# A change to a kernel

A Trainium2 kernel in Tile. Each change is traced through the code before it is run; then its result is given, and at the end why.

## The inputs

From the reference program:

~~~python
D_MODEL = 1024
BATCH = 1
SEQ = 256
DEPTH = 2
HEAD_DIM = 64
NSA_HEADS = 8
NSA_KV_HEADS = 2
NSA_GROUP = NSA_HEADS // NSA_KV_HEADS
RET_HEADS = 8
CMP_BLOCK = 32
CMP_STRIDE = 16
CMP_HIDDEN = 256
SEL_BLOCK = 64
N_SELECT = 16
N_LOCAL_SEL = 2
WINDOW = 512
Q_BLOCK = 128
RET_CHUNK = 128
D_FF = 3584
N_EXPERTS = 8
TOP_K = 2
PLE_DIM = 256
EPS = 1e-6
NEG_INF = -1e30
BIG = 1e9
N_DENSE = (DEPTH + 1) // 2
N_MOE = DEPTH // 2
NSA_Q_COLS = NSA_HEADS * HEAD_DIM
NSA_KV_COLS = NSA_KV_HEADS * HEAD_DIM
NSA_GATE_COLS = 3 * NSA_HEADS
RET_COLS = RET_HEADS * HEAD_DIM
SPLIT_SIZES = (NSA_Q_COLS,) + (NSA_KV_COLS,) * 6 + (NSA_GATE_COLS,) + (RET_COLS,) * 4
IN_COLS = NSA_Q_COLS + 6 * NSA_KV_COLS + NSA_GATE_COLS + 4 * RET_COLS
MIX_WIDTH = NSA_Q_COLS + RET_COLS
kernel_name = "hybrid_nsa_retention_moe_ple"
_drawn_inputs = setup_inputs
def setup_inputs(seed: int = 0) -> dict:
    key = jax.random.key(seed)
    k = jax.random.split(key, 21)
    nrm = lambda kk, shape, scale: jax.random.normal(kk, shape, jnp.float32) * scale
    gain = lambda kk, shape: 1.0 + 0.01 * jax.random.normal(kk, shape, jnp.float32)
    return {
        "x": nrm(k[0], (BATCH, SEQ, D_MODEL), 1.0),
        "p": nrm(k[1], (DEPTH, BATCH, SEQ, PLE_DIM), 1.0),
        "w_in": nrm(k[2], (DEPTH, D_MODEL, IN_COLS), D_MODEL ** -0.5),
        "w_out": nrm(k[3], (DEPTH, MIX_WIDTH, D_MODEL), MIX_WIDTH ** -0.5),
        "g_mix": gain(k[4], (DEPTH, D_MODEL)),
        "g_ffn": gain(k[5], (DEPTH, D_MODEL)),
        "g_ple": gain(k[6], (DEPTH, D_MODEL)),
        "g_final": gain(k[7], (D_MODEL,)),
        "cmp_pos": nrm(k[8], (DEPTH, 2, CMP_BLOCK, HEAD_DIM), 0.1),
        "cmp_w1": nrm(k[9], (DEPTH, 2, CMP_BLOCK, HEAD_DIM, CMP_HIDDEN), (CMP_BLOCK * HEAD_DIM) ** -0.5),
        "cmp_w2": nrm(k[10], (DEPTH, 2, CMP_HIDDEN, HEAD_DIM), CMP_HIDDEN ** -0.5),
        "ret_gn": gain(k[11], (DEPTH, RET_COLS)),
        "ffn_gate": nrm(k[12], (N_DENSE, D_MODEL, D_FF), D_MODEL ** -0.5),
        "ffn_up": nrm(k[13], (N_DENSE, D_MODEL, D_FF), D_MODEL ** -0.5),
        "ffn_down": nrm(k[14], (N_DENSE, D_FF, D_MODEL), D_FF ** -0.5),
        "moe_router": nrm(k[15], (N_MOE, D_MODEL, N_EXPERTS), D_MODEL ** -0.5),
        "moe_gate": nrm(k[16], (N_MOE, N_EXPERTS, D_MODEL, D_FF), D_MODEL ** -0.5),
        "moe_up": nrm(k[17], (N_MOE, N_EXPERTS, D_MODEL, D_FF), D_MODEL ** -0.5),
        "moe_down": nrm(k[18], (N_MOE, N_EXPERTS, D_FF, D_MODEL), D_FF ** -0.5),
        "ple_proj": nrm(k[19], (DEPTH, PLE_DIM, D_MODEL), PLE_DIM ** -0.5),
        "ple_gate": nrm(k[20], (DEPTH, D_MODEL, D_MODEL), D_MODEL ** -0.5),
    }
def setup_inputs(seed=0):
    import zlib
    import numpy as np
    out = dict(_drawn_inputs(seed))
    spreads = {}
    factors = {'g_ple': 200.0, 'g_final': 188.901, 'ret_gn': 10.033, 'g_ffn': 5.103, 'cmp_pos': 3.239}
    for name, (base, spread) in spreads.items():
        noise = np.random.default_rng([zlib.crc32(name.encode()), seed]).standard_normal(out[name].shape)
        drawn = base * np.exp(spread * noise) if base else spread * noise
        out[name] = __import__('jax').numpy.asarray(drawn.astype(out[name].dtype))
    for name, factor in factors.items():
        out[name] = (out[name] * factor).astype(out[name].dtype)
    return out
~~~

## The kernel

This version passes the check below. Parts that the changes do not touch are left out, as marked.

~~~python
from contextlib import ExitStack
import numpy as np
import concourse.bass as bass
import concourse.tile as tile
from concourse import mybir
from concourse._compat import with_exitstack
F32 = mybir.dt.float32
F32R = mybir.dt.float32r
I32 = mybir.dt.int32
AF = mybir.ActivationFunctionType
ALU = mybir.AluOpType
AX = mybir.AxisListType
S, D, FF, NE, PLE = 256, 1024, 3584, 8, 256
DEPTH = 2
KC = D // 128
NT = S // 128
FCH = FF // 512
# ... lines 18 to 24 stand in the diff
    c = {}
    c["ident"] = np.eye(128, dtype=np.float32)
    p = np.arange(128)[:, None]
    k = np.arange(256)[None, :]
    dist = (128 + p - k).astype(np.float64)
# ... lines 30 to 62 left out
    c["tri"] = (np.arange(128)[:, None] < np.arange(128)[None, :]).astype(np.float32)
    c["slots"] = np.broadcast_to(np.arange(128, dtype=np.float32)[None], (128, 128)).copy()
    e = np.arange(8)
    c["tie"] = np.broadcast_to((e[None, :] < e[:, None]).astype(np.float32).reshape(1, 64), (128, 64)).copy()
    names = ("ident", "qscale", "slopes", "cdist", "cmask", "comb", "vmask", "dist", "tri", "slots", "tie")
    small = {n: c.pop(n) for n in names}
    c["pack"] = np.concatenate([small[n] for n in names], axis=1)
    at, o = {}, 0
    for n in names:
        at[n] = (o, o + small[n].shape[1])
# ... lines 73 to 75 left out
def trunk(ctx: ExitStack, tc: tile.TileContext, a, cst, at, out, stop=None):
# ... lines 77 to 79 left out
    base = ctx.enter_context(tc.tile_pool(name="base", bufs=1))
    rawp = ctx.enter_context(tc.tile_pool(name="rawp", bufs=RAWS))
    hip = ctx.enter_context(tc.tile_pool(name="hip", bufs=PARTS))
    lop = ctx.enter_context(tc.tile_pool(name="lop", bufs=PARTS))
    nrm = ctx.enter_context(tc.tile_pool(name="nrm", bufs=1))
    small = ctx.enter_context(tc.tile_pool(name="small", bufs=2))
    psw = ctx.enter_context(tc.tile_pool(name="psw", bufs=4, space=bass.MemoryType.PSUM))
    psa = ctx.enter_context(tc.tile_pool(name="psa", bufs=4, space=bass.MemoryType.PSUM))
    def bank(n=512):
        w = psw.tile([128, 512], F32, name="w")
        return w
# ... lines 91 to 93 left out
    h = base.tile([128, NT, D], F32, name="h")
    pack = base.tile([128, cst["pack"].shape[1]], F32, name="pack")
    K = {n: pack[:, o0:o1] for n, (o0, o1) in at.items()}
    ident = K["ident"]
# ... lines 98 to 103 stand in the diff
        N.gains()
        for n in range(2):
            N.half(0, n)
    def rest_in(N):
        nc.sync.dma_start(h[:, 1], a["x"][0, 128:256, :])
        for n in range(2):
            N.half(1, n)
        nc.sync.dma_start(pack[:, 128:], cst["pack"][:, 128:])
        rows = nrm.tile([128, 128], F32, name="junk")
        nc.vector.memset(rows, 0.0)
        nc.scalar.dma_start(rows[0:8], a["ret_gn"].rearrange("i (c p) -> (i c) p", p=128))
        nc.scalar.dma_start(rows[8:72], a["cmp_pos"].rearrange("i k (j a) d -> (i k j) (a d)", a=2))
        return rows
    def transpose_rows(rows):
# ... lines 118 to 123 stand in the diff
        v = raw[:, :n].rearrange("p (a b) -> p a b", b=shape[1])
        nc.sync.dma_start(v, src)
        return raw, v
    def split(raw, shape, step=1):
        n = shape[0] * shape[1]
        hi = hip.tile([128, 2048], F32R, name="hi")
        lo = lop.tile([128, 2048], F32R, name="lo")
        for j in range(2 // step):
            c = slice(j * step * n // 2, (j + 1) * step * n // 2)
            nc.scalar.copy(hi[:, c], raw[:, c])
            nc.vector.tensor_tensor(lo[:, c], raw[:, c], hi[:, c].bitcast(F32), op=ALU.subtract)
        return tuple(x[:, :n].rearrange("p (a b) -> p a b", b=shape[1]) for x in (hi, lo))
    def weights(src, shape, pool=rawp, step=1):
        raw, _ = load(src, shape, pool)
        return split(raw, shape, step)
    def part(w, kk, cols=slice(None)):
        return pair(w, slice(None), kk, cols)
# ... lines 141 to 148 left out
    def pair(x, *ix):
        return x[0].__getitem__(ix), x[1].__getitem__(ix)
    def rsqrt(v, n):
# ... lines 152 to 155 left out
        nc.vector.tensor_scalar(x, v, EPS, None, op0=ALU.add)
        nc.vector.tensor_scalar(it, x.bitcast(I32), 1, None, op0=ALU.arith_shift_right)
        nc.vector.tensor_scalar(y.bitcast(I32), it, -1.0, float(0x5f3759df), op0=ALU.mult, op1=ALU.add)
        for _ in range(3):
            nc.vector.tensor_tensor(w, y, y, op=ALU.mult)
            nc.vector.scalar_tensor_tensor(w, w, -0.5, x, op0=ALU.mult, op1=ALU.mult)
            nc.vector.scalar_tensor_tensor(y, w, 1.5, y, op0=ALU.add, op1=ALU.mult)
        return y
    class Norm:
        def __init__(self, src):
            self.src = src
            self.g = nrm.tile([128, D], F32, name="gb")
            self.x = None
            self.ss = small.tile([128, NT, 2], F32, name="ss")
# ... lines 170 to 181 stand in the diff
            self.lo = nrm.tile([128, KC, S], F32R, name="xlo")
            return self.hi, self.lo
        def tile(self, t):
            q = slice(t * 128, (t + 1) * 128)
            for b in range(KC // 4):
                p = bank()
                for j in range(4):
                    k = 4 * b + j
                    nc.tensor.transpose(p[:, j * 128:(j + 1) * 128], self.x[:, t, k * 128:(k + 1) * 128], ident)
                pv = p.rearrange("p (k s) -> p k s", k=4)
                ks = slice(4 * b, 4 * b + 4)
                nc.scalar.copy(self.hi[:, ks, q], pv)
                nc.vector.tensor_tensor(self.lo[:, ks, q], pv, self.hi[:, ks, q].bitcast(F32), op=ALU.subtract)
        def factors(self, t, times=()):
            x, y, w, v = (small.tile([128, 1], F32, name="r1_" + c) for c in "xywv")
            it = small.tile([128, 1], I32, name="r1_i")
            ss = self.ss[:, t]
            nc.vector.scalar_tensor_tensor(x, ss[:, 0:1], EPS, ss[:, 1:2], op0=ALU.add, op1=ALU.add)
            nc.vector.tensor_scalar(it, x.bitcast(I32), 1, None, op0=ALU.arith_shift_right)
            nc.vector.tensor_scalar(y.bitcast(I32), it, -1.0, float(0x5f3759df), op0=ALU.mult, op1=ALU.add)
            nc.vector.scalar_tensor_tensor(w, y, y, x, op0=ALU.mult, op1=ALU.mult)
            nc.vector.scalar_tensor_tensor(y, w, -3.0, y, op0=ALU.add, op1=ALU.mult)
            nc.vector.scalar_tensor_tensor(w, y, y, x, op0=ALU.mult, op1=ALU.mult)
            nc.vector.scalar_tensor_tensor(v, w, -40.0 / 3.0, w, op0=ALU.add, op1=ALU.mult)
            nc.vector.scalar_tensor_tensor(y, v, 80.0, y, op0=ALU.add, op1=ALU.mult)
            r = small.tile([128, 1 + len(times)], F32, name=f"r{t}")
            for j, c in enumerate((1.0,) + tuple(times)):
                nc.vector.tensor_scalar(r[:, j:j + 1], y, c * -3.0 / 256.0, None, op0=ALU.mult)
            return [r[:, j:j + 1] for j in range(1 + len(times))]
    def along(rs):
        p = bank()
        for t in range(NT):
            d = small.tile([128, 128], F32, name="diag")
            nc.vector.tensor_scalar(d, ident, rs[t], None, op0=ALU.mult)
            nc.tensor.matmul(p[:, t * 128:(t + 1) * 128], ones, d, start=True, stop=True)
        R = nrm.tile([128, S], F32, name="R")
        nc.vector.tensor_copy(R, p[:, 0:S])
        return R
    def to_pair(pool, src, shape, name, bufs=None):
        hi = pool.tile(shape, F32R, name=name + "h", bufs=bufs)
        lo = pool.tile(shape, F32R, name=name + "l", bufs=bufs)
        nc.scalar.copy(hi, src)
        nc.vector.tensor_tensor(lo, src, hi.bitcast(F32), op=ALU.subtract)
        return hi, lo
    def accumulate(src, nk, lhs, finish, early=None, loaded=()):
        po = [[acc(), acc()] for t in range(NT)]
        nu = nk // 2
        def one(t, n, u, kk, w):
            k = 2 * u + kk
            mm3(po[t][n], lhs(k, t), part(w, kk, slice(n * 512, (n + 1) * 512)),
                start=(k == 0), stop=(k == nk - 1))
        held = []
        for u in range(nu):
            w = split(loaded[u], (2, 1024)) if u < len(loaded) else weights(src(u), (2, 1024))
# ... lines 236 to 253 left out
    def residual(N, rs=None):
        def finish(t, n, p):
            hs = h[:, t, n * 512:(n + 1) * 512]
# ... lines 257 to 262 left out
    def mixer(i, pool, N, after, between, then):
        x = N.begin()
        N.tile(0)
# ... lines 266 to 285 left out
        for t in range(NT):
            o = bank()
            proj(w, [(o, slice(0, 512), t, True)])
            if t == 0:
                between()
                N.tile(1)
# ... lines 292 to 332 left out
        for kv in range(2):
# ... lines 334 to 344 left out
            nc.scalar.copy(b, pu[:, 0:256])
            us.append(b)
        w = cols(1536, 280)
        pv = [acc(), acc()]
        jobs = [(pv[t][:, 0:280], slice(0, 280), t, True) for t in range(NT)]
        proj(w, jobs, (0,))
        pt = bank()
        for kv in range(2):
            for c in range(2):
                o = (kv * 2 + c) * 32
                nc.tensor.matmul(pt[:, o:o + 32], us[kv][:, c * 128:(c + 1) * 128], K["comb"], start=True, stop=True)
# ... lines 356 to 360 left out
        for t in range(NT):
            nc.vector.tensor_scalar(vsw[:, t].rearrange("p b c -> p (b c)"), pv[t][:, 0:256], rs[t], None, op0=ALU.mult)
            nc.scalar.activation(gates[:, t], pv[t][:, 256:280], AF.Exp, scale=f[t][1])
        nc.vector.tensor_scalar(gates, gates, 1.0, None, op0=ALU.add)
        nc.vector.reciprocal(gates, gates)
        gv = gates.rearrange("p t (b g r) -> p t b r g", b=3, g=2)
        pc = bank()
# ... lines 368 to 377 left out
        pvr = bank()
        hr = pool.tile([128, 2, 4, 32], F32, name="hr")
        nc.vector.tensor_copy(hr, hid[:, 1, :, None, :].to_broadcast([128, 2, 4, 32]))
        for c in range(2):
            nc.tensor.matmul(pvr[:, 0:64], hr[:, c].rearrange("p r n -> p (r n)"), w2[:, 1, c, :],
                             start=(c == 0), stop=(c == 1))
# ... lines 384 to 390 stand in the diff
                nc.tensor.matmul(ps[:, t * 128 + c * 32:t * 128 + c * 32 + 32], qT[:, c, t * 128:(t + 1) * 128],
                                 kcz, start=True, stop=True)
        lc = pool.tile([128, NT, 4, 2, 16], F32, name="hr")
        for t in range(NT):
            nc.vector.tensor_tensor(lc[:, t].rearrange("p c g n -> p (c g) n"),
                                    ps[:, t * 128:(t + 1) * 128].rearrange("p (h n) -> p h n", n=16),
                                    K["cdist"][:, None, t * 16:(t + 1) * 16].to_broadcast([128, 8, 16]), op=ALU.add)
        mc = pool.tile([128, 16], F32, name="mc")
        lcv = lc.rearrange("p t c g n -> p (t c g) n")
        nc.vector.tensor_tensor(lcv, lcv, K["slopes"][:, :, None].to_broadcast([128, 16, 16]), op=ALU.mult)
        nc.vector.tensor_reduce(mc, lcv, axis=AX.X, op=ALU.min)
        nc.vector.tensor_tensor(lcv, lcv, mc[:, :, None].to_broadcast([128, 16, 16]), op=ALU.subtract)
        nc.scalar.activation(lcv, lcv, AF.Exp, scale=-1.0)
        cm = K["cmask"].rearrange("p (t n) -> p t n", n=16)
# ... lines 405 to 408 left out
        nc.vector.tensor_reduce(sc, lcv, axis=AX.X, op=ALU.add)
# ... lines 410 to 415 left out
        for t in range(NT):
            nk = 128 * (t + 1)
            po = acc()
            pov = po.rearrange("p (c q) -> p c q", c=4)
            for bi, br in enumerate((2, 1)):
                for g in range(2):
                    P = pool.tile([128, 4, nk], F32, name="P", bufs=3)
                    mn = small.tile([128, 4], F32, name="mn")
                    sm = small.tile([128, 4], F32, name="sm")
                    for c2 in range(2):
# ... lines 426 to 431 left out
                        for j in range(2):
                            c = 2 * c2 + j
                            nc.vector.tensor_tensor_reduce(P[:, c], plv[:, j], K["dist"][:, 256 - nk:256], slope(g, c),
                                                           3e38, ALU.add, ALU.min, mn[:, c:c + 1])
                            nc.scalar.activation(P[:, c], P[:, c], AF.Exp, bias=mn[:, c:c + 1], scale=-1.0,
                                                 accum_out=sm[:, c:c + 1])
                    nc.vector.tensor_scalar(sm, sm, 1e-30, None, op0=ALU.max)
                    nc.vector.reciprocal(sm, sm)
                    nc.vector.tensor_tensor(sm, sm, gv[:, t, br, :, g], op=ALU.mult)
                    for c in range(4):
                        nc.vector.tensor_scalar(P[:, c], P[:, c], sm[:, c:c + 1], None, op0=ALU.mult)
                    for kc in range(t + 1):
                        pp = acc()
                        for c in range(4):
                            nc.tensor.transpose(pp[:, c * 128:(c + 1) * 128], P[:, c, kc * 128:(kc + 1) * 128], ident)
                        pT = pool.tile([128, 512], F32, name="pT", bufs=2)
                        if (g + kc) % 2:
                            nc.vector.tensor_copy(pT, pp)
                        else:
                            nc.scalar.copy(pT, pp)
                        nc.tensor.matmul(po[g * 64:(g + 1) * 64, :], vsw[:, kc, br - 1, g * 64:(g + 1) * 64], pT,
                                         start=(bi == 0 and kc == 0), stop=False, tile_position=(0, 64 * g),
                                         skip_group_check=True)
            if t == 0:
# ... lines 456 to 469 stand in the diff
                    for c in range(4)])
        qrT = pool.tile([128, 4, S], F32, name="qrT")
        for c2 in range(2):
            nc.scalar.copy(qrT[:, 2 * c2:2 * c2 + 2].rearrange("p c s -> p (c s)"), wb[c2])
        wk = cols(2328, 512)
        wb = [bank(), bank()]
        proj_t(wk, [(wb[c // 2][:, (c % 2) * 256:(c % 2 + 1) * 256], slice(c * 128, (c + 1) * 128), c % 2 == 0)
                    for c in range(4)])
        krT = nrm.tile([128, 4, S], F32, name="gb")
        for c2 in range(2):
            nc.scalar.copy(krT[:, 2 * c2:2 * c2 + 2].rearrange("p c s -> p (c s)"), wb[c2])
        wg_ = cols(2840, 512)
        wb = [bank(), bank()]
        jobs = [(wb[t], slice(0, 512), t, True) for t in range(2)]
        proj(wg_, jobs, (0,))
        proj(wg_, jobs, (1,), qk)
        sg = pool.tile([128, NT, 512], F32, name="qT")
        for t in range(NT):
            th = pool.tile([128, 512], F32, name="th")
            nc.scalar.activation(th, wb[t], AF.Tanh, scale=f[t][2])
            nc.vector.scalar_tensor_tensor(sg[:, t], th, 1.0, wb[t], op0=ALU.add, op1=ALU.mult)
        dec = nrm.tile([128, 2048], F32, name="xn")
# ... lines 492 to 513 left out
        for t in range(NT):
            p = acc()
            for hd in range(8):
                c, s = hd // 2, hd % 2
                e = slice(hd * 64, hd * 64 + 64)
# ... lines 519 to 523 left out
            nc.vector.tensor_reduce(mu, pw, axis=AX.X, op=ALU.add)
            nc.vector.tensor_scalar(mu, mu, 1.0 / 64, None, op0=ALU.mult)
            ce = cens[:, t]
            nc.vector.tensor_tensor(ce, pw, mu[:, :, None].to_broadcast([128, 8, 64]), op=ALU.subtract)
            sq = pool.tile([128, 8, 64], F32, name="th")
            nc.scalar.activation(sq, ce, AF.Square, scale=f[t][3])
            nc.vector.tensor_reduce(var[:, t], sq, axis=AX.X, op=ALU.add)
            cen.append(ce)
# ... lines 532 to 538 stand in the diff
        for t in range(NT):
            ce = cen[t]
            ri = rsqrt(var[:, t], 8)
            nc.vector.tensor_scalar(ri, ri, rs[t], f[t][2], op0=ALU.mult, op1=ALU.mult)
            nc.vector.tensor_tensor(ce, ce, ri[:, :, None].to_broadcast([128, 8, 64]), op=ALU.mult)
            cf = ce.rearrange("p h e -> p (h e)")
            nc.vector.tensor_tensor(cf, cf, sg[:, t], op=ALU.mult)
            p = bank()
            for c in range(4):
                nc.tensor.transpose(p[:, c * 128:(c + 1) * 128], cf[:, c * 128:(c + 1) * 128], ident)
            pw = p.rearrange("p (c q) -> p c q", c=4)
            q = slice(t * 128, (t + 1) * 128)
            for c in range(4):
                g = gT[:, 4 * i + c:4 * i + c + 1]
                nc.scalar.activation(mr_[0][:, c, q], pw[:, c], AF.Copy, scale=g)
                nc.vector.scalar_tensor_tensor(mr_[1][:, c, q], pw[:, c], g, mr_[0][:, c, q].bitcast(F32),
                                               op0=ALU.mult, op1=ALU.subtract)
        for _ in prod:
            pass
    def dense(i, pool, keep, N, after):
        x = N.begin()
        N.tile(0)
        N.tile(1)
# ... lines 562 to 564 left out
        wd = a["ffn_down"][f].rearrange("(k p) n -> p k n", p=128)
        def up(m):
            pb = {}
            for nm, src in (("g", wg), ("u", wu)):
                pb[nm] = [bank(), bank()]
                for u in range(2):
                    w = weights(src[:, 4 * u:4 * u + 4, m * 512:(m + 1) * 512], (4, 512))
                    for c in range(4):
                        o = pb[nm][c // 2][:, (c % 2) * 256:(c % 2 + 1) * 256]
                        for kk in range(4):
                            mm3(o, part(w, kk, slice(c * 128, (c + 1) * 128)),
                                pair(x, slice(None), 4 * u + kk), start=(u == 0 and kk == 0 and c % 2 == 0),
# ... lines 577 to 579 left out
            hs = []
            for c2 in range(2):
                sg = pool.tile([128, 512], F32, name="fs", bufs=2)
                nc.vector.tensor_tensor(sg.rearrange("p (c s) -> p c s", c=2), pb["g"][c2].rearrange("p (c s) -> p c s", c=2),
                                        R[0][:, None, :].to_broadcast([128, 2, S]), op=ALU.mult)
                nc.scalar.activation(sg, sg, AF.Silu)
                pr = pool.tile([128, 512], F32, name="fp", bufs=2)
                nc.vector.tensor_tensor(pr, sg, pb["u"][c2], op=ALU.mult)
                hs.append(to_pair(pool, pr, [128, 512], "fh", bufs=4))
            return hs
        H, rs, R = {}, [], []
        def scales():
            rs.extend(N.factors(t)[0] for t in range(NT))
            R.append(along(rs))
        def lhs(k, t):
            o = (k % 2) * 256 + t * 128
            return pair(H[k // 4][(k // 2) % 2], slice(None), slice(o, o + 128))
        down = accumulate(lambda u: wd[:, 2 * u:2 * u + 2, :], 4 * FCH, lhs, residual(after(), rs))
        for m in range(FCH):
            H[m] = up(m)
            if m:
                next(down)
                next(down)
        pp = ple_proj(i, pool, keep)
# ... lines 604 to 618 stand in the diff
            for n in range(2):
                o = bank()
                for kk in range(2):
                    mm3(o, pair(pT, slice(None), slice(kk * 256 + t * 128, kk * 256 + (t + 1) * 128)),
                        part(w, kk, slice(n * 512, (n + 1) * 512)), start=(kk == 0), stop=(kk == 1))
                nc.scalar.activation(pp[:, t, n * 512:(n + 1) * 512], o, AF.Copy, scale=0.5)
        return pp
    def ple(i, pool, N, pp, after, loaded=()):
        x = N.begin()
        N.tile(0)
        nxt = after()
        rs = []
        def second():
            N.tile(1)
            rs.extend(N.factors(t, (0.5,)) for t in range(NT))
        wg = a["ple_gate"][i].rearrange("(k p) n -> p k n", p=128)
        def finish(t, n, p):
            g = pool.tile([128, 512], F32, name="pg", bufs=2)
            nc.scalar.activation(g, p, AF.Tanh, scale=rs[t][1])
            nc.vector.scalar_tensor_tensor(g, g, 1.0, pp[:, t, n * 512:(n + 1) * 512], op0=ALU.add, op1=ALU.mult)
            hs = h[:, t, n * 512:(n + 1) * 512]
            nc.vector.tensor_tensor(hs, hs, g, op=ALU.add)
            nxt.half(t, n)
# ... lines 642 to 648 stand in the diff
        rs = []
# ... lines 650 to 660 stand in the diff
        sel = pool.tile([128, NT, NE], F32R, name="sel")
        lg = pool.tile([128, NT, NE], F32, name="lg")
        lT = rp.tile([NE, S], F32, name="lT")
        tie = K["tie"].rearrange("p (e f) -> p e f", f=NE)
        plt = bank()
        for t in range(NT):
            q = slice(t * 128, (t + 1) * 128)
            xt = []
            for b in range(KC // 4):
                p = bank()
# ... lines 671 to 683 stand in the diff
            rk = rp.tile([128, NE], F32, name="rk", bufs=2)
            mine = lg[:, t, :, None].to_broadcast([128, NE, NE])
            other = lg[:, t, None, :].to_broadcast([128, NE, NE])
            nc.vector.tensor_tensor(c1, other, mine, op=ALU.is_gt)
            nc.vector.tensor_tensor(c2, other, mine, op=ALU.is_equal)
            nc.vector.tensor_tensor(c2, c2, tie, op=ALU.mult)
            nc.vector.tensor_tensor(c1, c1, c2, op=ALU.add)
            nc.vector.tensor_reduce(rk, c1, axis=AX.X, op=ALU.add)
            nc.vector.tensor_scalar(sel[:, t], rk, 1.5, None, op0=ALU.is_lt)
            pp = bank()[:, 0:NE]
            nc.tensor.matmul(pp, tri[:, 0], sel[:, t], start=True, stop=(t == 0))
            if t:
# ... lines 696 to 701 stand in the diff
        def weigh():
            gate = gates[:, :, :, 0]
            mx = pool.tile([128, NT], F32, name="mx")
            nc.vector.tensor_reduce(mx, lg, axis=AX.X, op=ALU.max)
            nc.vector.tensor_tensor(gate, lg, mx[:, :, None].to_broadcast([128, NT, NE]), op=ALU.subtract)
            nc.scalar.activation(gate, gate, AF.Exp)
            nc.vector.tensor_tensor(gate, gate, sel.bitcast(F32), op=ALU.mult)
            nc.vector.tensor_reduce(mx, gate, axis=AX.X, op=ALU.add)
            nc.vector.reciprocal(mx, mx)
            nc.vector.tensor_tensor(gate, gate, mx[:, :, None].to_broadcast([128, NT, NE]), op=ALU.mult)
            for t in range(NT):
                nc.vector.tensor_copy(gates[:, t, :, 1], rs[t].to_broadcast([128, NE]))
            ov = pool.tile([128, NT * NE], F32, name="ov")
            nc.vector.tensor_scalar(ov, pos.rearrange("p t e -> p (t e)"), CAP - 0.5, None, op0=ALU.is_gt)
            ov1 = pool.tile([128, 1], F32, name="ov1")
            nc.vector.tensor_reduce(ov1, ov, axis=AX.X, op=ALU.add)
            pov = bank()
            nc.tensor.matmul(pov[:, 0:1], ones, ov1, start=True, stop=True)
            nc.vector.tensor_copy(ovi, pov[:, 0:1])
        wg, wu = (a[n][f].rearrange("e (k p) n -> e p k n", p=128) for n in ("moe_gate", "moe_up"))
        wd = a["moe_down"][f].rearrange("e (k p) n -> e p k n", p=128)
        def experts(shift, xp, raws, nb):
            def select(e2):
                sm = xp.tile([128, NT, 2, 128], F32R, name="selm")
                for t in range(NT):
                    for j in range(2):
                        e = 2 * e2 + j
                        if shift:
                            nc.vector.tensor_scalar(sm[:, t, j], K["slots"], float(shift), pos[:, t, e:e + 1],
                                                    op0=ALU.add, op1=ALU.is_equal)
                        else:
# ... lines 733 to 746 stand in the diff
                    for t in range(NT):
                        nc.tensor.matmul(p[:, 2 * j:2 * j + 2], sm[:, t, j].bitcast(F32), gates[:, t, 2 * e2 + j],
# ... lines 749 to 754 stand in the diff
                    p = bank()
                    for kk in range(2):
                        k = 2 * k2 + kk
                        for t in range(NT):
                            nc.tensor.matmul(p[:, kk * 256:(kk + 1) * 256], src[:, t, k * 128:(k + 1) * 128],
                                             sm[:, t].rearrange("p j s -> p (j s)"), start=(t == 0), stop=(t == NT - 1))
                    pk = p.rearrange("p (k j s) -> p k j s", k=2, j=2)
                    for j in range(2):
                        dst = xg[j][v][:, 2 * k2:2 * k2 + 2]
                        nc.scalar.copy(dst, pk[:, :, j])
            def column(src, e, m, xg):
                o = bank()
                for u in range(2):
                    w = weights(src[e, :, 4 * u:4 * u + 4, m * 512:(m + 1) * 512], (4, 512), raws, 2)
                    for kk in range(4):
                        k = 4 * u + kk
                        mm3(o, pair(xg[e % 2], slice(None), k), part(w, kk), start=(k == 0), stop=(k == KC - 1))
                return o
            def turn(sg):
# ... lines 774 to 809 stand in the diff
                for k2 in range(KC // 2):
# ... lines 811 to 829 stand in the diff
                pd = [acc(), acc()]
                for m in range(FCH):
                    og = column(wg, e, m, G[3])
# ... lines 833 to 852 stand in the diff
            experts(0, xp, rawp, 2)
        def overflow():
            flag = nc.values_load(ovi[0:1, 0:1], min_val=0, max_val=128 * NT * NE)
# ... lines 856 to 861 stand in the diff
            nc.sync.dma_start(out[0, t * 128:(t + 1) * 128, :], h[:, t])
    def row(name, i):
        return a[name][i:i + 1, :]
# ... lines 865 to 870 stand in the diff
            return box[key]
        return make
    for i in range(DEPTH):
        loaded = ()
        with tc.tile_pool(name="mixp", bufs=1) as pool:
            N = box["mix"]
            mixer(i, pool, N, later("ffn", row("g_ffn", i)),
                  (lambda: rows.append(rest_in(N))) if i == 0 else lambda: None,
# ... lines 879 to 881 left out
        with ExitStack() as ctx1:
            def open_pool(name):
                return ctx1.enter_context(tc.tile_pool(name=name, bufs=1))
            if i % 2 == 0:
                keep = open_pool("keep")
# ... lines 887 to 903 stand in the diff
                later("mix", row("g_mix", i + 1) if i + 1 < DEPTH else a["g_final"]), loaded)
        if stop == f"ple{i}":
            return finish()
    N = box["mix"]
    for t in range(NT):
        r = N.factors(t)[0]
        for n in range(2):
            y = N.x[:, t, n * 512:(n + 1) * 512]
            if n:
                nc.vector.tensor_scalar(y, y, r, None, op0=ALU.mult)
            else:
                nc.scalar.activation(y, y, AF.Copy, scale=r)
            nc.sync.dma_start(out[0, t * 128:(t + 1) * 128, n * 512:(n + 1) * 512], y)
def arrays_of(inputs):
# ... lines 918 to 920 left out
    q = q.reshape(DEPTH, D, 2, 4, 64).transpose(0, 1, 3, 2, 4).reshape(DEPTH, D, 512)
    a["w_in"] = np.concatenate((vr, kw, ks, kc, vc, q, vs, vw, gl, qr, kr, gr), axis=2)
    w = a["w_out"].copy()
    w[:, :512] = a["w_out"][:, :512].reshape(DEPTH, 2, 4, 64, D).transpose(0, 2, 1, 3, 4).reshape(DEPTH, 512, D)
    a["w_out"] = w
    return a
def build(nc, a, stop=None):
# ... lines 928 to 932 left out
    cs, at = shape_constants()
    cst = {n: dram("cst_" + n, v) for n, v in cs.items()}
    out = nc.dram_tensor("out_y", (1, S, D), F32, kind="ExternalOutput").ap()
    with tile.TileContext(nc) as tc:
        trunk(tc, args, cst, at, out, stop=stop)
# ... lines 938 to 945 left out
~~~

## The check

Each version is built for the chip and then run in the instruction-level simulator with its race detector on. The run must end, and the outputs must be finite and agree with the reference within bounds. A version can fail by a data race, a semaphore race, a deadlock, NaN or inf, wrong values, a read of memory that it has not written, or a refusal by the build. The simulator fills memory that was never written with NaN and refuses most reads of bytes that still belong to an earlier tile. Tile gives a tile its slot at its first write; tiles of one tag take their slots in the order in which the code first writes them, while other ready work may be reordered; a deadlock over slots is found when the kernel is built.

## Change 1, to the kernel above

~~~diff
--- before.py
+++ after.py
@@ -18,7 +18,7 @@
 CAP = 128
 BIG = 1e30
 EPS = 1e-6
-RAWS, PARTS = 7, 3
+RAWS, PARTS = 8, 3
 def slope(g, r):
     return 2.0 ** -(g * 4 + r + 1)
 def shape_constants():
@@ -98,6 +98,8 @@
     gT = base.tile([128, 128], F32, name="gT")
     ones = base.tile([128, 128], F32, name="ones")
     nc.vector.memset(ones, 1.0)
+    tri = base.tile([128, 2, 128], F32R, name="tri")
+    rt = base.tile([128, KC, NE], F32, name="rt")
     def residual_in(N):
         nc.sync.dma_start(h[:, 0], a["x"][0, 0:128, :])
         nc.scalar.dma_start(ident, cst["pack"][:, 0:128])
@@ -118,6 +120,8 @@
         pg = bank()
         nc.tensor.transpose(pg[:, 0:128], rows, ident)
         nc.scalar.copy(gT, pg[:, 0:128])
+        nc.scalar.copy(tri[:, 0], K["tri"])
+        nc.scalar.copy(tri[:, 1], ones)
     def load(src, shape, pool=rawp):
         n = shape[0] * shape[1]
         raw = pool.tile([128, 2048], F32, name="raw")
@@ -170,12 +174,12 @@
         def gains(self):
             nc.sync.dma_start(self.g, bass.AP(tensor=self.src.tensor, offset=self.src.offset, ap=[[0, 128], [1, D]]))
             return self
-        def half(self, t, n):
+        def half(self, t, n, pool=nrm):
             if self.x is None:
                 self.x = nrm.tile([128, NT, D], F32, name="xn")
             ns = slice(n * 512, (n + 1) * 512)
             nc.vector.tensor_tensor(self.x[:, t, ns], h[:, t, ns], self.g[:, ns], op=ALU.mult)
-            junk = nrm.tile([128, 512], F32, name="junk")
+            junk = pool.tile([128, 512], F32, name="junk")
             nc.scalar.activation(junk, h[:, t, ns], AF.Square, scale=1.0 / 32.0, accum_out=self.ss[:, t, n:n + 1])
         def begin(self):
             self.hi = nrm.tile([128, KC, S], F32R, name="xhi")
@@ -384,7 +388,7 @@
         vb = pool.tile([128, 8, 64], F32, name="th")
         nc.vector.tensor_tensor(vb, pvr[:, None, 0:64].to_broadcast([128, 8, 64]),
                                 K["vmask"][:, :, None].to_broadcast([128, 8, 64]), op=ALU.mult)
-        mn_ = [pool.tile([128, 4, S], F32R, name="mn" + z) for z in "hl"]
+        mns = []
         ps = acc()
         for t in range(NT):
             for c in range(4):
@@ -456,14 +460,15 @@
                 ppt = acc()
                 for t2 in range(NT):
                     nc.tensor.transpose(ppt[:, t2 * 128:(t2 + 1) * 128], lc[:, t2].rearrange("p c g n -> p (c g n)"), ident)
-                pcT = pool.tile([128, NT, 128], F32, name="pcT")
+                pcT = pool.tile([128, NT, 128], F32, name="us0")
                 nc.scalar.copy(pcT.rearrange("p t q -> p (t q)"), ppt[:, 0:256])
             for c in range(4):
                 nc.tensor.matmul(pov[:, c], vb[:, 2 * c:2 * c + 2].rearrange("p g d -> p (g d)"), pcT[:, t],
                                  start=False, stop=(c == 3), skip_group_check=True)
-            q = slice(t * 128, (t + 1) * 128)
-            nc.scalar.copy(mn_[0][:, :, q], pov)
-            nc.vector.tensor_tensor(mn_[1][:, :, q], pov, mn_[0][:, :, q].bitcast(F32), op=ALU.subtract)
+            mn_ = [pool.tile([128, 4, 128], F32R, name=z) for z in (("kz1", "kz2") if t else ("mnh", "mnl"))]
+            nc.scalar.copy(mn_[0], pov)
+            nc.vector.tensor_tensor(mn_[1], pov, mn_[0].bitcast(F32), op=ALU.subtract)
+            mns.append(mn_)
         wq = cols(1816, 512)
         wb = [bank(), bank()]
         proj_t(wq, [(wb[c // 2][:, (c % 2) * 256:(c % 2 + 1) * 256], slice(c * 128, (c + 1) * 128), c % 2 == 0)
@@ -532,7 +537,8 @@
         mr_ = [pool.tile([128, 4, S], F32R, name=z) for z in ("vr", "xs")]
         wo = a["w_out"][i].rearrange("(k p) n -> p k n", p=128)
         prod = accumulate(lambda u: wo[:, 2 * u:2 * u + 2, :], KC,
-                            lambda k, t: pair(mn_ if k < 4 else mr_, slice(None), k % 4, slice(t * 128, (t + 1) * 128)),
+                            lambda k, t: (pair(mns[t], slice(None), k) if k < 4 else
+                                          pair(mr_, slice(None), k - 4, slice(t * 128, (t + 1) * 128))),
                             residual(after()))
         next(prod)
         next(prod)
@@ -604,15 +610,15 @@
         for _ in down:
             pass
         return pp
-    def ple_proj(i, pool, keep):
-        pin = pool.tile([128, NT, PLE], F32, name="pin")
+    def ple_proj(i, pool, keep, name="pT", bufs=1):
+        pin = nrm.tile([128, NT, PLE], F32, name="junk")
         nc.sync.dma_start(pin, a["p"][i, 0].rearrange("(t p) d -> p t d", p=128))
         pb = bank()
         for c in range(2):
             for t in range(NT):
                 nc.tensor.transpose(pb[:, c * 256 + t * 128:c * 256 + (t + 1) * 128],
                                     pin[:, t, c * 128:(c + 1) * 128], ident)
-        pT = to_pair(pool, pb, [128, 512], "pT")
+        pT = to_pair(pool, pb, [128, 512], name, bufs)
         w = weights(a["ple_proj"][i].rearrange("(k p) n -> p k n", p=128), (2, 1024))
         pp = keep.tile([128, NT, D], F32, name="pp")
         for t in range(NT):
@@ -642,7 +648,7 @@
         for _ in accumulate(lambda u: wg[:, 2 * u:2 * u + 2, :], KC,
                             lambda k, t: pair(x, slice(None), k, slice(t * 128, (t + 1) * 128)), finish, second, loaded):
             pass
-    def moe(i, pool, N):
+    def moe(i, pool, N, N2, aside):
         f = i // 2
         xhi = nrm.tile([128, NT, D], F32R, name="xhi")
         xlo = nrm.tile([128, NT, D], F32R, name="xlo")
@@ -650,11 +656,6 @@
         gates = pool.tile([128, NT, NE, 2], F32, name="gate")
         pos = pool.tile([128, NT, NE], F32, name="pos")
         ovi = pool.tile([128, 1], I32, name="ovi")
-        tri = pool.tile([128, 2, 128], F32R, name="tri")
-        nc.scalar.copy(tri[:, 0], K["tri"])
-        nc.scalar.copy(tri[:, 1], ones)
-        rt = pool.tile([128, KC, NE], F32, name="rt")
-        nc.sync.dma_start(rt, a["moe_router"][f].rearrange("(k p) e -> p k e", p=128))
         rtr = ExitStack()
         rp = rtr.enter_context(tc.tile_pool(name="rtr", bufs=1))
         pl = acc()
@@ -671,13 +672,14 @@
                 for j in range(4):
                     k = 4 * b + j
                     nc.tensor.transpose(p[:, j * 128:(j + 1) * 128], N.x[:, t, k * 128:(k + 1) * 128], ident)
-                xt.append(rp.tile([128, 4, 128], F32, name="xft", bufs=2))
+                xt.append(rp.tile([128, 4, 128], F32, name="xft", bufs=4))
                 nc.scalar.copy(xt[b].rearrange("p j s -> p (j s)"), p)
             for k in range(KC):
                 nc.tensor.matmul(pl[0:NE, q], rt[:, k, :], xt[k // 4][:, k % 4], start=(k == 0), stop=(k == KC - 1))
             nc.scalar.copy(lT[:, q], pl[0:NE, q])
             rs.append(N.factors(t)[0])
             nc.tensor.transpose(plt[:, t * NE:(t + 1) * NE], lT[:, q], ident[0:NE, 0:NE])
+        for t in range(NT):
             nc.vector.tensor_scalar(lg[:, t], plt[:, t * NE:(t + 1) * NE], rs[t], None, op0=ALU.mult)
             c1 = rp.tile([128, NE, NE], F32, name="c1", bufs=2)
             c2 = rp.tile([128, NE, NE], F32, name="c2", bufs=2)
@@ -696,6 +698,7 @@
                 nc.tensor.matmul(pp, tri[:, 1], sel[:, 0], start=False, stop=True)
             nc.vector.scalar_tensor_tensor(pos[:, t], pp, 1.0, sel[:, t].bitcast(F32), op0=ALU.add, op1=ALU.mult)
             nc.vector.tensor_scalar(pos[:, t], pos[:, t], -1.0, None, op0=ALU.add)
+        for t in range(NT):
             nc.scalar.copy(xhi[:, t], N.x[:, t])
             nc.vector.tensor_tensor(xlo[:, t], N.x[:, t], xhi[:, t].bitcast(F32), op=ALU.subtract)
         rtr.close()
@@ -733,14 +736,8 @@
                             nc.vector.tensor_scalar(sm[:, t, j], K["slots"], pos[:, t, e:e + 1], None, op0=ALU.is_equal)
                 xg = [[xp.tile([128, KC, 128], F32R, name="xg" + z, bufs=nb + 1) for z in "hl"] for j in range(2)]
                 return [sm, None, None, xg]
-            def slots(e2, G):
+            def factors(e2, G):
                 sm = G[0]
-                G[1] = sT = xp.tile([128, 2, S], F32R, name="selt", bufs=nb)
-                p = bank()
-                for j in range(2):
-                    for t in range(NT):
-                        nc.tensor.transpose(p[:, j * 256 + t * 128:j * 256 + (t + 1) * 128], sm[:, t, j].bitcast(F32), ident)
-                nc.scalar.copy(sT.rearrange("p j s -> p (j s)"), p)
                 G[2] = gs = xp.tile([128, 2, 3], F32, name="gs", bufs=nb)
                 p = bank()
                 for j in range(2):
@@ -749,6 +746,14 @@
                                          start=(t == 0), stop=(t == NT - 1))
                 nc.vector.tensor_copy(gs[:, :, 0:2], p[:, 0:4].rearrange("p (j c) -> p j c", j=2))
                 nc.vector.tensor_tensor(gs[:, :, 2], gs[:, :, 0], gs[:, :, 1], op=ALU.mult)
+            def back(G):
+                sm = G[0]
+                G[1] = sT = xp.tile([128, 2, S], F32R, name="selt")
+                p = bank()
+                for j in range(2):
+                    for t in range(NT):
+                        nc.tensor.transpose(p[:, j * 256 + t * 128:j * 256 + (t + 1) * 128], sm[:, t, j].bitcast(F32), ident)
+                nc.scalar.copy(sT.rearrange("p j s -> p (j s)"), p)
             def gather(G, k2):
                 sm, _, _, xg = G
                 for v, src in enumerate((xhi, xlo)):
@@ -774,36 +779,27 @@
                 p = bank()
                 for c in range(4):
                     nc.tensor.transpose(p[:, c * 128:(c + 1) * 128], sg[:, c * 128:(c + 1) * 128], ident)
-                return to_pair(xp, p, [128, 512], "fh", bufs=2)
-            def down(e, m, hT, pd):
+                return to_pair(xp, p, [128, 512], "fh", bufs=nb)
+            def down(e, m, hT, pd, step=2):
                 for u in range(2):
-                    w = weights(wd[e, :, 4 * m + 2 * u:4 * m + 2 * u + 2, :], (2, 1024), raws, 2)
+                    w = weights(wd[e, :, 4 * m + 2 * u:4 * m + 2 * u + 2, :], (2, 1024), raws, step)
                     for kk in range(2):
                         c = 2 * u + kk
                         for n in range(2):
                             mm3(pd[n], pair(hT, slice(None), slice(c * 128, (c + 1) * 128)),
                                 part(w, kk, slice(n * 512, (n + 1) * 512)),
                                 start=(m == 0 and c == 0), stop=(m == FCH - 1 and c == 3))
-            def leave(e, pd, gs):
-                j = e % 2
-                y = (xp if shift else nrm).tile([128, 2, D], F32R, name="xn")
-                yh, yl = y[:, 0], y[:, 1]
-                for n in range(2):
-                    ns = slice(n * 512, (n + 1) * 512)
-                    nc.scalar.activation(yh[:, ns], pd[n], AF.Copy, scale=gs[:, j, 2:3])
-                    nc.vector.scalar_tensor_tensor(yl[:, ns], pd[n], gs[:, j, 2:3], yh[:, ns].bitcast(F32),
-                                                   op0=ALU.mult, op1=ALU.subtract)
-                return yh, yl
-            def scatter(e, y, sT):
-                for t in range(NT):
-                    for n in range(2):
-                        ns = slice(n * 512, (n + 1) * 512)
-                        p = bank()
-                        st = sT[:, e % 2, t * 128:(t + 1) * 128]
-                        nc.tensor.matmul(p, st, y[0][:, ns], start=True, stop=False)
-                        nc.tensor.matmul(p, st, y[1][:, ns], start=False, stop=True)
-                        hs = h[:, t, ns]
-                        nc.vector.tensor_tensor(hs, p, hs, op=ALU.add)
+            def leave(e, n, pd, gs, y):
+                g = gs[:, e % 2, 2:3]
+                nc.scalar.activation(y[0], pd[n], AF.Copy, scale=g)
+                nc.vector.scalar_tensor_tensor(y[1], pd[n], g, y[0].bitcast(F32), op0=ALU.mult, op1=ALU.subtract)
+            def scatter(e, t, n, y, sT):
+                p = bank()
+                st = sT[:, e % 2, t * 128:(t + 1) * 128]
+                nc.tensor.matmul(p, st, y[0], start=True, stop=False)
+                nc.tensor.matmul(p, st, y[1], start=False, stop=True)
+                hs = h[:, t, n * 512:(n + 1) * 512]
+                nc.vector.tensor_tensor(hs, p, hs, op=ALU.add)
             prev = left = None
             def routed(e2):
                 G = select(e2)
@@ -811,19 +807,32 @@
                     gather(G, k2)
                 if not e2 and not shift:
                     weigh()
-                slots(e2, G)
+                factors(e2, G)
+                if shift:
+                    back(G)
                 return G
-            def finish_prev():
-                e, m, hT, pd, g = prev
-                down(e, m, hT, pd)
-                return (e, leave(e, pd, g[2]), g[1]) if m == FCH - 1 else None
             def drain():
                 e, m, sg, pd, g = prev
-                down(e, m, turn(sg), pd)
-                scatter(e, leave(e, pd, g[2]), g[1])
+                down(e, m, turn(sg), pd, 1)
+                if shift:
+                    for n in range(2):
+                        y = xp.tile([128, 2, 512], F32R, name="y")
+                        y = y[:, 0], y[:, 1]
+                        leave(e, n, pd, g[2], y)
+                        for t in range(NT):
+                            scatter(e, t, n, y, g[1])
+                    return
+                y = [xp.tile([128, 2, 512], F32R, name="xg" + z, bufs=nb + 1) for z in "hl"]
+                y = [(v[:, 0], v[:, 1]) for v in y]
+                for n in range(2):
+                    leave(e, n, pd, g[2], y[n])
+                for t in range(NT):
+                    for n in range(2):
+                        scatter(e, t, n, y[n], g[1])
+                        N2.half(t, n)
             G = nxt = routed(0)
             for e in range(NE):
-                if nb == 1 and e and e % 2 == 0:
+                if shift and e and e % 2 == 0:
                     drain()
                     prev, nxt = None, routed(e // 2)
                 G = nxt if e % 2 == 0 else G
@@ -833,20 +842,35 @@
                     if prev is not None:
                         prev = prev[:2] + (turn(prev[2]),) + prev[3:]
                     if left is not None:
-                        scatter(*left)
+                        pe, y, sT = left
                         left = None
+                        for t in range(NT):
+                            for n in range(2):
+                                scatter(pe, t, n, y[n], sT)
                     ou = column(wu, e, m, G[3])
                     sg = xp.tile([128, 512], F32, name="fs", bufs=nb)
                     nc.scalar.activation(sg, og, AF.Silu, scale=G[2][:, e % 2, 1:2])
                     nc.vector.tensor_tensor(sg, sg, ou, op=ALU.mult)
-                    if nb > 1 and e % 2 and e + 1 < NE:
-                        if m == 1:
-                            nxt = select(e // 2 + 1)
-                            slots(e // 2 + 1, nxt)
-                        elif 2 <= m < 6:
-                            gather(nxt, m - 2)
+                    if not shift:
+                        if m == 2 and e % 2 == 0:
+                            back(G)
+                        if e % 2 and e + 1 < NE:
+                            if m == 1:
+                                nxt = select(e // 2 + 1)
+                                factors(e // 2 + 1, nxt)
+                            elif 2 <= m < 6:
+                                gather(nxt, m - 2)
+                        if e == NE - 1 and m == 2:
+                            aside(xp)
                     if prev is not None:
-                        left = finish_prev()
+                        pe, pm, hT, ppd, g = prev
+                        down(pe, pm, hT, ppd)
+                        if pm == FCH - 1:
+                            y = nrm.tile([128, 2, 2, 512], F32R, name="xn")
+                            y = [(y[:, n, 0], y[:, n, 1]) for n in range(2)]
+                            for n in range(2):
+                                leave(pe, n, ppd, g[2], y[n])
+                            left = (pe, y, g[1])
                     prev = (e, m, sg, pd, G)
             drain()
         with tc.tile_pool(name="exp", bufs=1) as xp:
@@ -856,6 +880,9 @@
             with tc.tile_pool(name="ovf", bufs=1) as xp, tc.tile_pool(name="raw2", bufs=1) as rp:
                 with tc.If(flag > 0):
                     experts(CAP, xp, rp, 1)
+                    for t in range(NT):
+                        for n in range(2):
+                            N2.half(t, n, xp)
         return overflow
     def finish():
         for t in range(NT):
@@ -865,6 +892,7 @@
     box = {"mix": Norm(row("g_mix", 0))}
     residual_in(box["mix"])
     rows = []
+    nc.sync.dma_start(rt, a["moe_router"][0].rearrange("(k p) e -> p k e", p=128))
     def later(key, src):
         def make():
             box[key] = Norm(src).gains()
@@ -887,17 +915,15 @@
                 with tc.tile_pool(name="ffnp", bufs=1) as pool:
                     pp = dense(i, pool, keep, box["ffn"], later("ple", row("g_ple", i)))
             else:
-                overflow = moe(i, open_pool("moep"), box["ffn"])
-                keep = open_pool("keep")
-                with tc.tile_pool(name="projp", bufs=1) as pool:
-                    pp = ple_proj(i, pool, keep)
+                pool = open_pool("moep")
+                kept = []
                 later("ple", row("g_ple", i))()
+                overflow = moe(i, pool, box["ffn"], box["ple"],
+                               lambda xp: kept.append(ple_proj(i, xp, pool, "fh", 2)))
+                pp = kept[0]
                 wg = a["ple_gate"][i].rearrange("(k p) n -> p k n", p=128)
                 loaded = [load(wg[:, 2 * u:2 * u + 2, :], (2, 1024))[0] for u in range(4)]
                 overflow()
-                for t in range(NT):
-                    for n in range(2):
-                        box["ple"].half(t, n)
             if stop == f"ffn{i}":
                 return finish()
             ple(i, open_pool("plep"), box["ple"], pp,
~~~

### Trace

1. The diff, in order:
   - `RAWS` 7 to 8: one more 8 KiB `raw` slot.
   - `tri` and `rt` move to `base`; `tri` is filled in `transpose_rows`, and `rt` is loaded by a DMA after `residual_in`.
   - `half` takes a pool for `junk`.
   - `mn_` becomes two tiles per `t`, `mnh`/`mnl` then `kz1`/`kz2`; `pcT` takes tag `us0`; the `lhs` of `prod` follows.
   - `ple_proj` puts `pin` in `nrm` tag `junk`, with name and bufs as arguments.
   - `moe` takes `N2` and `aside`; `xft` goes to 4 bufs; the `t` loop is split in three.
   - `slots` becomes `factors` and `back`; `selt` has 1 buf.
   - `leave`, `scatter`, `drain` and the inlined `finish_prev` change the homes of `y`, and `drain` calls `N2.half`.
   - `overflow` recomputes `N2.half` inside the `If`; the caller makes `N2` before `moe`.

2. `tri` and `rt`. Is `tri` written before `tri[:, 0]` is read? `transpose_rows` copies `K["tri"]` after `rest_in` has loaded `pack[:, 128:]`, in layer 0, while `moe` runs at i = 1. `rt` is written by the DMA at the start from `moe_router[0]`, and f = 1 // 2 = 0. The index agrees, and Tile orders the copies behind the DMA.

3. `mns`. For t = 0 the pair is `mnh`/`mnl`, for t = 1 `kz1`/`kz2`, each [128, 4, 128]. `lhs(k, t)` reads `mns[t][:, k]` for k < 4 and `mr_[:, k - 4]` above. The old `k % 4` gives the same index. The first writers of `kz1` and `kz2` and the `pool.tile` call of `us0` are in lines left out; the last printed use of `us` is the `comb` matmul, before `pcT`. Nothing printed contradicts the reuse.

4. Split router loop. `lT` and `plt` hold both halves, `lg[:, t]` is read from `plt[:, t*8:(t+1)*8]`, and `rs[t]` is appended in the first loop. At t = 1 the accumulate matmul reads `sel[:, 0]`, written at t = 0. The two `xhi[:, t]` copies still precede `experts`. `xft` has four tiles over two t, covered by 4 bufs.

5. `selt` with one buffer. With no shift, `back(G)` runs at even e, m = 2. The last reader of the previous pair's `sT` is the `left` scatter of e - 1, at m = 1 of that same e. For e = 2: `left` is set at m = 0 with `g[1]` of pair 0, scattered at m = 1, and `back` writes at m = 2. `selm` is rewritten by `select` at odd e, m = 1, after `back` of its pair. The order closes.

6. `aside` at e = 7, m = 2. `pin` takes `junk` of `nrm`; `N2.half` takes it again only in `drain`. `fhh`/`fhl` have nb = 2 slots: one holds the current `turn`, the other takes `pT`. Its last readers are the matmuls of `ple_proj`, traced before the next `turn`. `pp` lives in `moep`, which stays open through `ple`. No cycle there.

7. `drain` with no shift. `y` uses tags `xgh`/`xgl`, [128, 2, 512] at 4 KiB, the size of [128, 8, 128]. There are 3 slots, pair 3 uses two, and pair 2's are free after e = 5. The third serves.

8. `N2.x`. `N2` is `box["ple"]`, made before `moe` with `x` None. In the first `drain`, `N2.half(0, 0)` runs `self.x = nrm.tile([128, NT, D], F32, name="xn")`. `nrm` has `bufs=1`, so tag `xn` has one slot. Who held it? First the ffn norm's `N.x`, last read at the `xlo` subtraction; then the routed `y` tiles, for pe = 0 to 6. The last, pe = 6, is written at e = 7, m = 0 and scattered at e = 7, m = 1. So `N2.x` takes the slot in the drain without a cycle.

9. How long does `N2.x` live? `half` tests `if self.x is None`, so the later calls in `overflow` write the same tile, and `N2.tile` in `ple` transposes `self.x[:, t, ...]`. Its accesses run from the drain of `experts(0, ...)`, over the whole `If`, into `ple`.

10. Does anything first write another `xn` of `nrm` in between? `overflow` calls `experts(CAP, xp, rp, 1)`, so shift = 128. By hand:
    - e = 0: seven trips, m = 0..6; prev ends as (0, 6, ...).
    - e = 1: the test `if shift and e and e % 2 == 0` is false, since e is odd. prev stays.
    - e = 1, m = 0: `prev` is turned, then `if prev is not None:` gives pe = 0, pm = 6. FCH = 3584 // 512 = 7, so `pm == FCH - 1` holds, and `y = nrm.tile([128, 2, 2, 512], F32R, name="xn")` runs.

    No condition on `shift` guards that line. The removed `leave` had `(xp if shift else nrm).tile(... name="xn")`, which kept the overflow pass off `nrm`; only the shifted `drain` now uses `xp`. The same occurs at e = 3, 5 and 7.

11. What does that new tile wait for? `leave` at e = 1, m = 0 writes it first, and needs the only `xn` slot. The slot is released after all accessors of `N2.x`. Those include the four `N2.half` multiplies placed after `experts` inside the `If`, and the transposes in `ple`. These come after the `leave` in the code: the multiplies read `h`, which the overflow scatters update, beginning with the scatter of that very `y` at e = 1, m = 1. So `y` waits for the release of `N2.x`, the release waits for the multiplies, and the multiplies wait for `h` written from `y`.

12. Could the `If` not be taken, and so avoid it? Its body is traced and given slots when the kernel is built, whatever `flag` holds. Could reordering break the cycle? The data edge through `h` runs against it on every order, and one buffer leaves no second slot.

13. Space. `raw` grows by 8 KiB, `base` by 1 KiB for `tri` and 256 bytes for `rt`. Against that, `tri` and `rt` leave `moep`, `selt` halves, `pin` leaves its pools and `mn_` shrinks. A total cannot be formed, because pool lines are left out. New operands are legal by engine: ScalarE and VectorE evacuate PSUM, and no GpSimd or DMA touches it.

14. Weighing. The router, mixer and `aside` changes close. The slot cycle on `xn` is certain on every schedule and is met when the kernel is built, ahead of any run-time check. A space refusal is possible but unsupported by the printed lines. The forecast is that scheduling the overflow block finds no slot for `y` and reports a deadlock.

Verdict before the run: it deadlocks (chance of passing: 4 in 100).

### Result

The version deadlocked.

~~~text
DeadlockException: Deadlock detected!
Tile selm_16898 (needed by I-16899, InstTensorScalarPtr from kernel.py::733) is waiting for a slot of tag 'selm' (without tag= or offset=, a tile's tag is its name) of pool 'ovf' (bufs=1); all of that tag's slots are held by selm_15059.
Tile xn_14235 (needed by I-14236, InstActivation from kernel.py::794) is waiting for a slot of tag 'xn' (without tag= or offset=, a tile's tag is its name) of pool 'nrm' (bufs=1); all of that tag's slots are held by xn_13165.
Tile raw_14425 (needed by I-14426, InstDMACopy from kernel.py::129) is waiting for a slot of tag 'raw' (without tag= or offset=, a tile's tag is its name) of pool 'raw2' (bufs=1); all of that tag's slots are held by raw_14397.
Tile hi_14399 (needed by I-14401, InstTensorCopy from kernel.py::137) is waiting for a slot of tag 'hi' (without tag= or offset=, a tile's tag is its name) of pool 'hip' (bufs=3); all of that tag's slots are held by hi_14305, hi_14323, hi_14381.
If the tiles on a line above must be live at the same time, raise bufs= for their tag or give some of them another tag.
  line 969, in kernel: feed = build(nc, arrays_of(inputs))
  line 962, in build: with tile.TileContext(nc) as tc:
~~~

## Trying a fix

Steps 10 and 11 found it: `xn_14235` is the shifted `y`, first written by `leave` (line 794); `xn_13165` is `N2.x`, holding the only `nrm` slot. A repair must keep every shifted `y` in `xp`; `drain`'s existing 4 KiB `y` tile suffices.

~~~diff
--- before.py
+++ after.py
@@ -801,4 +801,11 @@
                 hs = h[:, t, n * 512:(n + 1) * 512]
                 nc.vector.tensor_tensor(hs, p, hs, op=ALU.add)
+            def settle(e, pd, g):
+                for n in range(2):
+                    y = xp.tile([128, 2, 512], F32R, name="y")
+                    y = y[:, 0], y[:, 1]
+                    leave(e, n, pd, g[2], y)
+                    for t in range(NT):
+                        scatter(e, t, n, y, g[1])
             prev = left = None
             def routed(e2):
@@ -816,10 +823,5 @@
                 down(e, m, turn(sg), pd, 1)
                 if shift:
-                    for n in range(2):
-                        y = xp.tile([128, 2, 512], F32R, name="y")
-                        y = y[:, 0], y[:, 1]
-                        leave(e, n, pd, g[2], y)
-                        for t in range(NT):
-                            scatter(e, t, n, y, g[1])
+                    settle(e, pd, g)
                     return
                 y = [xp.tile([128, 2, 512], F32R, name="xg" + z, bufs=nb + 1) for z in "hl"]
@@ -866,5 +868,7 @@
                         pe, pm, hT, ppd, g = prev
                         down(pe, pm, hT, ppd)
-                        if pm == FCH - 1:
+                        if shift and pm == FCH - 1:
+                            settle(pe, ppd, g)
+                        elif pm == FCH - 1:
                             y = nrm.tile([128, 2, 2, 512], F32R, name="xn")
                             y = [(y[:, n, 0], y[:, n, 1]) for n in range(2)]
~~~

Every shifted expert now leaves through tag `y` of `ovf`, so no overflow tile asks for `xn` of `nrm`. Each half of `y` is scattered before the next is written, so one slot serves, and `left` stays None. No buffer is added beyond the change's own. The waits on `selm`, `raw` and `hi` should clear as consequences. The remaining risk is a hidden space refusal or another slot cycle, since pool lines are left out. Chance of passing: 86 in 100.

The patched version passed the check.

The run confirms that no slot cycle or space refusal remains in the build, and the simulator run passed as well; the patched version was not run on a chip. The patch cures the fault. It gives up the shifted pass's deferred scatter, and with one `y` slot the second half waits for the first half's scatters. Where the cause writes "the only `nrm` slot", it is the only slot of tag `xn`; `nrm` holds other tags too. Where it writes that a repair "must" keep every shifted `y` in `xp`, that is too strict: a tag that `N2.x` does not hold, or a second `xn` slot, would also break this cycle, if the space allows it.

## Why change 1 failed

The rule is the check's statement that a tile gets its slot at its first write: with `bufs=1`, a new tile of a tag cannot be written while an earlier tile of that tag still has accesses to come. The wait is a deadlock where one of those accesses itself depends on the new tile, as the `N2.half` multiplies in the `If` do through `h`.

The passing kernel was protected by `(xp if shift else nrm).tile(...)` in `leave`, and by calling `half` on the `ple` norm only after `overflow()`, so no overflow tile met a live `N2.x`.

On a chip. The build stops while the instructions are being ordered, so no program exists and nothing reaches a chip.

The trace in hindsight. Steps 8 to 11 decided it, and they hold: the lifetime of `N2.x`, the run by hand to `e` = 1, m = 0, and the edge back through `h`. One clause of step 10, "only the shifted `drain` now uses `xp`", is true of the overflow pass alone: the unshifted `drain` takes its `y` from `xp` too, as tags `xgh` and `xgl`. FCH is 7, and the overflow pass has four `half` calls. Step 3 rested partly on left-out lines for `kz1`, `kz2` and `us0`, and step 13 formed no space total. Its list of growth also left out `pp`, 8 KiB that now stands in `moep` while `exp` is open, the two added `xft` slots, 4 KiB, and the `junk` tile in `ovf`, 2 KiB. The patched version passed the check with those hunks unchanged, which settles both doubts as far as the check goes.

To carry over. When a change creates a long-lived tile earlier, list every other first write of its pool and tag within the new lifetime, including passes behind an `If`. Such a write is a deadlock when the tag has no free slot and the release of every held slot depends on the new tile. Where a removed expression chose the pool by a flag, run the flagged path's loop by hand to see whether its replacement can still reach the shared tag.
